# A change to a kernel

A Trainium2 kernel in Tile. Each change is traced through the code before it is run; then its result is given, and at the end why.

## The inputs

From the reference program:

~~~python
D_MODEL = 1024
BATCH = 1
SEQ = 256
DEPTH = 2
CHUNK = 64
N_META = 16
CONV_WIDTH = 31
POOL_WINDOWS = (2, 4, 8, 16)
N_POOL_GROUPS = len(POOL_WINDOWS)
POOL_GROUP = D_MODEL // N_POOL_GROUPS
D_FF = 2816
N_EXPERTS = 8
TOP_K = 2
D_FF_EXPERT = 3584
N_MIX_A = (DEPTH + 1) // 2
N_MIX_B = DEPTH // 2
N_DENSE = (DEPTH + 1) // 2
N_MOE = DEPTH // 2
RMS_EPS = 1e-6
LN_EPS = 1e-5
DEPTH_2 = 1
HEAD_DIM = 64
NSA_HEADS = 8
NSA_KV_GROUPS = 2
NSA_HPG = NSA_HEADS // NSA_KV_GROUPS
NSA_WIDTH = NSA_HEADS * HEAD_DIM
NSA_KV_WIDTH = NSA_KV_GROUPS * HEAD_DIM
CMP_LEN = 32
CMP_STRIDE = 16
CMP_HIDDEN = 2 * HEAD_DIM
SLC_BLOCK = 64
SLC_TOPN = 16
WINDOW = 512
MOBA_HEADS = 8
MOBA_WIDTH = MOBA_HEADS * HEAD_DIM
MOBA_BLOCK = 256
MOBA_TOPK = 3
TOTAL_HEADS = NSA_HEADS + MOBA_HEADS
Q_CHUNK = 32
COL_WIDTHS = (NSA_WIDTH, 6 * NSA_KV_WIDTH, 3 * NSA_HEADS, NSA_WIDTH, 3 * MOBA_WIDTH, MOBA_WIDTH, 2 * D_MODEL)
DEPTH_3 = 1
LRU_W = 256
LRU_BLOCKS = 4
LRU_BLOCK_W = LRU_W // LRU_BLOCKS
def setup_inputs(seed=0):
    out = dict(first_inputs(seed))
    for name, value in second_inputs(seed + 1).items():
        if name != "x":
            out[name + "_2"] = value
    for name, value in third_inputs(seed + 2).items():
        if name != "x":
            out[name + "_3"] = value
    return out
def setup_inputs(seed=0):
    import zlib
    import numpy as np
    out = dict(_drawn_inputs(seed))
    spreads = {}
    factors = {'cmp_pe_k_2': 8.0,
     'norm_mix_g_3': 5.151,
     'lru_ba_3': 26.22,
     'lru_bx_3': 8.0,
     'mlstm_ig_b_3': 64.0,
     'norm_ffn_g_3': 5.549,
     'final_norm_g_3': 7.673}
    for name, (base, spread) in spreads.items():
        noise = np.random.default_rng([zlib.crc32(name.encode()), seed]).standard_normal(out[name].shape)
        drawn = base * np.exp(spread * noise) if base else spread * noise
        out[name] = __import__('jax').numpy.asarray(drawn.astype(out[name].dtype))
    for name, factor in factors.items():
        out[name] = (out[name] * factor).astype(out[name].dtype)
    return out
~~~

## The kernel

This version passes the check below. Parts that the changes do not touch are left out, as marked.

~~~python
# ... lines 1 to 3 stand in the diff
import concourse.tile as tile
from concourse import mybir
F32 = mybir.dt.float32
F32R = mybir.dt.float32r
I32 = mybir.dt.int32
AF = mybir.ActivationFunctionType
OP = mybir.AluOpType
AX = mybir.AxisListType
PSUM = bass.MemoryType.PSUM
P = 128
D = 1024
KC = D // P
SEQ = 256
NMETA = 16
T0 = SEQ + NMETA
TAPS = 31
FF = 2816
NE = 8
FE = 3584
HD = 64
# ... lines 24 to 29 stand in the diff
class Kit:
    def __init__(self, ctx, tc):
        self.tc, self.nc = tc, tc.nc
        self.rows, self.pre, self.done, self.pieces, self.wide, self.turn = {}, {}, {}, 2, True, 0
        self.const = ctx.enter_context(tc.tile_pool(name="const", bufs=1, reuse_waits="tile"))
        self.bufs, self.order, self.nth = {"raw": 5, "big": 5}, ("raw",), 0
        self.rawp = ctx.enter_context(tc.tile_pool(name="rawp", bufs=1))
        self.hip = ctx.enter_context(tc.tile_pool(name="hip", bufs=3))
        self.lop = ctx.enter_context(tc.tile_pool(name="lop", bufs=2))
        self.ps = ctx.enter_context(tc.tile_pool(name="ps", bufs=1, space=PSUM))
        nc = self.nc
        jp = self.const.tile([P, P], F32, name="jp")
        nc.gpsimd.iota(jp, pattern=[[1, P]], base=0, channel_multiplier=-1,
                       allow_small_or_imprecise_dtypes=True)
        self.ident = self.const.tile([P, P], F32, name="ident")
        nc.vector.tensor_scalar(self.ident, jp, 0.0, None, op0=OP.is_equal)
        self.identr = self.const.tile([P, P], F32R, name="identr")
        nc.vector.tensor_copy(self.identr, self.ident)
        self.upper = self.const.tile([P, P], F32R, name="upper")
        nc.vector.tensor_scalar(self.upper, jp, 0.0, None, op0=OP.is_gt)
        self.jp = jp
        self.slots = self.const.tile([P, 2 * P], F32, name="slots")
        nc.gpsimd.iota(self.slots, pattern=[[1, 2 * P]], base=0, channel_multiplier=0,
# ... lines 53 to 63 left out
    def mm_tile(self, shape, name="mm"):
        self.turn = 1 - self.turn if self.wide else 0
        return self.ps.tile(shape, F32, tag=("mm", "sc")[self.turn], name=name, bufs=2)
    def sc_tile(self, shape, name="sc"):
        return self.ps.tile(shape, F32, tag="sc", name=name, bufs=2)
    def acc_tile(self, shape, name="acc"):
        return self.ps.tile(shape, F32, tag="acc", name=name, bufs=2)
    def tp_tile(self, shape, dt=F32, name="tp"):
        return self.ps.tile(shape, dt, tag="tp", name=name, bufs=2)
    def stream(self, parts, key=None, turn=False):
        if key in self.done:
            return self.done.pop(key)
        raw = self.pre.pop(key, None) if key is not None else None
        return self.parts_of(self.load(parts) if raw is None else raw, turn)
    def load(self, parts):
# ... lines 79 to 85 left out
        raw = self.raw_tile([P, a, n], self.order[self.nth % len(self.order)])
        self.nth += 1
        at = 0
        for v in parts:
            if parts[0].shape[1] == KC:
                nc.sync.dma_start(raw[:, :, at:at + v.shape[2]], v)
                at += v.shape[2]
# ... lines 93 to 99 left out
    def parts_of(self, raw, turn=False):
        nc = self.nc
        _, a, n = raw.shape
        hi = self.hip.tile([P, a, n], F32R, tag="whi", name="whi")
        lo = self.lop.tile([P, a, n], F32R, tag="wlo", name="wlo")
# ... lines 105 to 118 left out
    def mm3(self, out, lhi, llo, rhi, rlo, start, stop):
        mm = self.nc.tensor.matmul
        mm(out, lhi, rhi, start=start, stop=False)
        mm(out, lhi, rlo, start=False, stop=False)
        mm(out, llo, rhi, start=False, stop=stop)
    def split(self, hi, lo, src):
        self.nc.scalar.copy(hi, src)
        self.nc.vector.tensor_sub(lo, src, f(hi))
    def row_bcast(self, pool, vec, name):
        t = pool.tile([P, D], F32, name=name)
        self.nc.gpsimd.dma_start(t, bass.AP(tensor=vec.tensor, offset=vec.offset,
                                            ap=[[0, P], [1, D]]))
        return t
    def load_rows(self, queue, groups, vr):
        at = 0
        for _, ap in groups:
            for r0 in range(0, ap.shape[0], 16):
                r1 = min(r0 + 16, ap.shape[0])
                queue.dma_start(vr[at + r0:at + r1, 0:ap.shape[1]], ap[r0:r1])
            at += ap.shape[0]
    def load_vectors(self, name, queue, groups, vr, heat=0):
# ... lines 140 to 142 left out
        at = 0
        if any(ap.shape[1] < D for _, ap in groups):
            nc.vector.memset(vr[0:R], 0.0)
        for names, ap in groups:
            for k, n in enumerate(names):
                self.rows[n] = vec, at + k
            at += ap.shape[0]
        if queue:
            self.load_rows(queue, groups, vr)
        tp = self.tp_tile([P, KC, 64])
        if heat:
            self.heated = self.heat(self.onesr[:, None, :].to_broadcast([P, 4, P]), heat,
                                    tp.rearrange("p c r -> p (c r)"))
        for c in range(KC):
            nc.tensor.transpose(tp[:, c, 0:R], vr[0:R, c * P:(c + 1) * P], self.ident[0:R, 0:R])
        nc.vector.tensor_copy(vec, tp[:, :, 0:R])
    def v(self, name, c, k=0):
        vec, r = self.rows[name]
        return vec[:, c, r + k:r + k + 1]
    def gain_product(self, name, a, b):
        (va, ra), (vb, rb) = self.rows[a], self.rows[b]
        t = self.const.tile([P, KC, 1], F32, name=name)
        self.nc.vector.tensor_mul(t, va[:, :, ra:ra + 1], vb[:, :, rb:rb + 1])
        self.rows[name] = t, 0
    def add_square(self, pool, ss, x, c, tag="sq", bufs=2, acc=None):
        first = acc is not None and c == 0
        sq = acc if first else pool.tile(list(x.shape), F32, tag=tag, name="sq", bufs=bufs)
        self.nc.scalar.activation(sq, x, AF.Square)
        if acc is None:
# ... lines 172 to 180 left out
    def warm(self, func, after, square=False):
        junk = self.const.tile([1, 2], F32, name="warm", bufs=2)
        src = after[0:1, 0:1]
        if square:
            self.nc.scalar.activation(junk[:, 0:1], src, AF.Square)
            src = junk[:, 0:1]
        self.nc.scalar.activation(junk[:, 1:2], src, func)
    def heat(self, rhs, n, ps=None):
        ps = self.mm_tile([P, 512], name="heat") if ps is None else ps
        for _ in range(n):
            last = self.nc.tensor.matmul(ps, self.identr, rhs, start=True, stop=True)
        return last
# ... lines 193 to 198 stand in the diff
        nc = self.nc
        ss = pool.tile([P, 2], F32, name=name)
        for i in range(2):
            junk = pool.tile([P, D], F32, tag=tag, name="junk")
            nc.scalar.activation(junk, x[:, i, :], AF.Square, accum_out=ss[:, i:i + 1])
        nc.scalar.activation(ss, ss, AF.Sqrt, bias=self.eps[:, 0:1], scale=1.0 / D)
        nc.vector.reciprocal(ss, ss)
        return ss
    def row_norm_turn(self, pool, hi, lo, x, gain, tmp=None):
# ... lines 208 to 212 left out
        for c in range(KC):
            tp = self.tp_tile([P, 2 * P])
            for i in range(2):
                nc.tensor.transpose(tp[:, i * P:(i + 1) * P], xn[:, i, c * P:(c + 1) * P], self.ident)
            nc.scalar.activation(hi[:, c, :], tp, AF.Copy, scale=self.v(gain, c))
            nc.vector.scalar_tensor_tensor(lo[:, c, :], tp, self.v(gain, c), f(hi[:, c, :]),
                                           op0=OP.mult, op1=OP.subtract)
    def token_row(self, pool, s, name):
        d = pool.tile([P, 2, P], F32, tag="m", name="diag", bufs=2)
        for i in range(2):
            self.nc.vector.tensor_scalar(d[:, i, :], self.ident, s[:, i:i + 1], None, op0=OP.mult)
        ps = self.tp_tile([P, 2, P])
        self.nc.tensor.matmul(ps, self.ones, d, start=True, stop=True)
# ... lines 226 to 228 left out
    def gain_turn(self, hi, lo, x, gain):
        for c in range(KC):
            tp = self.tp_tile([P, 2 * P])
            for i in range(2):
                self.nc.tensor.transpose(tp[:, i * P:(i + 1) * P], x[:, i, c * P:(c + 1) * P], self.ident)
            self.gain_split(hi[:, c, :], lo[:, c, :], tp, gain, c)
    def proj_cols(self, w, hi, lo, n, evac, width=P, tile=None):
        whi, wlo = w
        for j in range(whi.shape[2] // width):
            ps = (tile or self.mm_tile)([P, n])
            s = slice(j * width, (j + 1) * width)
            for k in range(KC):
                self.mm3(ps[0:width], whi[:, k, s], wlo[:, k, s], hi[:, k, :], lo[:, k, :],
                         k == 0, k == KC - 1)
            evac(j, ps)
    def proj_rows(self, ws, hi, lo, evac):
        n = ws[0][0].shape[2]
        ps = [self.mm_tile([P, n], name=f"pr{i}") for i in range(2)]
        done = 0
        for whi, wlo in ws:
            for i in range(2):
                ts = slice(i * P, (i + 1) * P)
                for k in range(whi.shape[1]):
                    kk = done + k
                    self.mm3(ps[i], hi[:, kk, ts], lo[:, kk, ts], whi[:, k, :], wlo[:, k, :],
                             kk == 0, kk == KC - 1)
            done += whi.shape[1]
        for i in range(2):
            evac(i, ps[i])
    def turn_split(self, hi, lo, src, n):
        for c in range(n):
            tp = self.tp_tile([P, 2 * P])
# ... lines 261 to 263 left out
    def out_rows(self, w, hi, lo, nk, evac):
        ps = [[(self.mm_tile if i else self.acc_tile)([P, 512], name=f"po{i}{h}") for h in range(2)]
              for i in range(2)]
        for k0 in range(0, nk, 2):
            whi, wlo = self.stream(w[:, k0:k0 + 2, :])
            last = k0 + 2 == nk
            for i, h, k in (((i, h, k) for i in range(2) for h in range(2) for k in range(2)) if last else
                            ((i, h, k) for k in range(2) for i in range(2) for h in range(2))):
                ts, ns = slice(i * P, (i + 1) * P), slice(h * 512, (h + 1) * 512)
# ... lines 273 to 276 left out
def view(w):
    return w.rearrange("(k p) n -> p k n", p=P)
def first_dense(K, I, xT, r1, mixed):
    tc, nc = K.tc, K.nc
    with ExitStack() as s0:
# ... lines 282 to 319 left out
        with tc.tile_pool(name="conv", bufs=1, reuse_waits="tile") as cv:
            conformer(K, I, cv, uhi, ulo, r)
        r = main.tile([P, T0], F32, name="r2")
        with tc.tile_pool(name="ffn0", bufs=1, reuse_waits="tile") as fp:
# ... lines 324 to 352 left out
            own = [fp.tile([P, NF - KC, T0], F32R, name=f"h{n}") for n in ("hi", "lo")]
            hhi, hlo = ([o[:, k, :] for k in range(NF - KC)] + [u[:, k, :] for k in range(KC)]
                        for o, u in zip(own, (uhi, ulo)))
            WG, WU = view(I["ffn_w_gate"][0]), view(I["ffn_w_up"][0])
            gate_up_cols(K, fp, lambda t: WG[:, :, t * 256:(t + 1) * 256],
                         lambda t: WU[:, :, t * 256:(t + 1) * 256], vhi, vlo, r, hhi, hlo, T0)
            WD = view(I["ffn_w_down"][0])
            ss = K.tp_tile([P, T0], name="ss3")
            pw = [K.raw_tile([P, KC, 256], name=f"pw{n}", dt=F32R) for n in "hl"]
            K.split(*pw, K.load(I["pool_w_group"][0].rearrange("g (k p) n -> p (g k) n", p=P)))
            for t in range(4):
                pd = [K.acc_tile([P, T0], name=f"pd{j}") for j in range(2)]
                for k0 in range(0, NF, 8):
                    nk = min(8, NF - k0)
                    whi, wlo = K.stream(WD[:, k0:k0 + nk, t * 256:(t + 1) * 256])
# ... lines 368 to 378 left out
                xh, xl = (fp.tile([P, 2, T0], F32R, name=f"x{n}", bufs=2) for n in "hl")
# ... lines 380 to 390 left out
def conformer(K, I, cv, uhi, ulo, r):
# ... lines 392 to 403 left out
    def conv_tensor(c, taps=TAPS, between={}):
        pc = K.acc_tile([P, T0])
# ... lines 406 to 419 left out
    for t in range(4):
# ... lines 421 to 423 left out
        def ev_g(j, ps):
            sg = cv.tile([P, T0], F32, name="sg", bufs=2)
# ... lines 426 to 447 left out
    for c in half[2:]:
        pc = conv_tensor(c)
# ... lines 450 to 454 left out
    ps = K.mm_tile([P, T0])
    for i in half:
        nc.tensor.matmul(ps, K.mean_w, y[:, i, :], start=i == half[0], stop=i == half[-1])
    nc.scalar.activation(m0, ps, AF.Copy, scale=2.0)
    ss = K.tp_tile([P, T0], name="ssy")
    def about_mean(c, *args):
        pc = conv_tensor(c, *args)
# ... lines 462 to 477 left out
    about_mean(7, TAPS, {PC: lambda: [K.add_square(cv, ss, y[:, i, :], i, tag="sg") for i in half],
                         3 * PC: lambda: [add(c) for c in (4, 2, 3)]})
    add(7)
    K.heat(K.onesr[:, None, :].to_broadcast([P, 4, P]), 34)
# ... lines 482 to 487 left out
    K.warm(AF.Silu, var)
    rs = cv.tile([P, T0], F32, tag="up", name="rs", bufs=8)
    for c in range(KC):
        nc.vector.tensor_sub(y[:, c, :], y[:, c, :], dm)
    nc.vector.reciprocal(rs, var)
    for c in range(KC):
        nc.vector.tensor_mul(y[:, c, :], y[:, c, :], rs)
        nc.scalar.activation(y[:, c, :], y[:, c, :], AF.Silu, bias=K.v("ln_b", c), scale=K.v("ln_g", c))
        K.split(uhi[:, c, :], ulo[:, c, :], y[:, c, :])
def gate_up_cols(K, pool, wg_of, wu_of, uhi, ulo, r, hhi, hlo, n):
    nc = K.nc
    for t in range(FF // 256):
        wg = K.stream(wg_of(t))
        wu = K.stream(wu_of(t))
        sg = {}
        def ev_g(j, ps):
            s = pool.tile([P, n], F32, name="sgl", bufs=2)
            if r is None:
                nc.scalar.activation(s, ps, AF.Silu)
            else:
                nc.vector.tensor_mul(s, ps, r)
                nc.scalar.activation(s, s, AF.Silu)
            sg[j] = s
        def ev_u(j, ps):
            h = pool.tile([P, n], F32, name="hid", bufs=2)
            nc.vector.tensor_mul(h, ps, sg[j])
            if r is not None:
                nc.vector.tensor_mul(h, h, r)
            K.split(hhi[2 * t + j], hlo[2 * t + j], h)
        K.proj_cols(wg, uhi, ulo, n, ev_g)
        K.proj_cols(wu, uhi, ulo, n, ev_u)
def first_pool(K, xT, mixed, r):
    tc, nc = K.tc, K.nc
    with tc.tile_pool(name="pool", bufs=1, reuse_waits="tile") as pp:
        z = pp.tile([P, KC, NMETA + T0], F32, name="z")
        nc.gpsimd.memset(z[:, :, 0:NMETA], 0.0)
        for g in (0, 1, 3, 2):
            cs = slice(2 * g, 2 * g + 2)
            (nc.gpsimd if g == 3 else nc.vector).tensor_mul(z[:, cs, NMETA:], mixed[:, cs, :],
                                                            r[:, None, :].to_broadcast([P, 2, T0]))
            if g:
                nc.gpsimd.tensor_sub(xT[:, cs, NMETA:], xT[:, cs, NMETA:], z[:, cs, 2 * NMETA:])
        for g in range(4):
            cs, w = slice(2 * g, 2 * g + 2), 2 << g
            win = pp.tile([P, 2, T0], F32, name="win", bufs=2)
            if g == 0:
                nc.vector.tensor_sub(win, z[:, cs, NMETA - 1:NMETA + T0 - 1], z[:, cs, NMETA:])
            else:
                for j in range(2):
                    nc.vector.tensor_tensor_scan(win[:, j, :], z[:, 2 * g + j, NMETA:],
                                                 z[:, 2 * g + j, NMETA - w:NMETA + T0 - w], 0.0,
# ... lines 539 to 544 stand in the diff
        tc, nc = K.tc, K.nc
        self.comb = pool.tile([P, 2, NE], F32, name="comb")
        self.slot = pool.tile([P, 2, NE], F32, name="slot")
        self.rms = pool.tile([P, 2], F32, name="rms")
        self.sq = pool.tile([P, 2, 2], F32, name="sq")
        self.e = pool.tile([P, 2, 3], F32, name="e")
        self.t = pool.tile([P, 2, NE], F32, name="tc")
        self.over = pool.tile([1, 1], I32, name="over")
# ... lines 553 to 558 stand in the diff
            pl = K.mm_tile([NE, SEQ])
            def logits(c0, c1):
                for c in range(c0, c1):
                    nc.tensor.matmul(pl, wr[:, c, :], h3T[:, c, :], start=c == 0, stop=c == KC - 1)
            def turned(h, i, ps):
                ns = slice(h * 512, (h + 1) * 512)
                for q in range(4):
                    nc.tensor.transpose(ps[:, q * P:(q + 1) * P], h3T[:, 4 * h + q, i * P:(i + 1) * P], K.ident)
                nc.scalar.copy(self.xhi[:, i, ns], ps)
                nc.scalar.copy(row[:, i, ns], ps)
                nc.gpsimd.tensor_sub(self.xlo[:, i, ns], row[:, i, ns], f(self.xhi[:, i, ns]))
            logits(0, 4)
            turned(0, 0, K.tp_tile([P, 512]))
            logits(4, 6)
            turned(0, 1, K.tp_tile([P, 512]))
            logits(6, 8)
            LT = tmp.tile([NE, SEQ], F32, name="LT")
            nc.vector.tensor_copy(LT, pl)
            L = K.mm_tile([P, 2, NE])
            for i in range(2):
                nc.tensor.transpose(L[:, i, :], LT[:, i * P:(i + 1) * P], K.ident[0:NE, 0:NE])
            for i in range(2):
                turned(1, i, K.acc_tile([P, 512]))
            K.heat(self.xhi[:, 1, 0:512], HEAT2)
            self.choose(tmp, L, i8)
            for i in range(2):
                for h in range(2):
                    junk = tmp.tile([P, 512], F32, name="junk", bufs=2)
                    nc.scalar.activation(junk, row[:, i, h * 512:(h + 1) * 512], AF.Square,
                                         accum_out=self.sq[:, i, h:h + 1])
    def choose(self, tmp, L, i8):
        K = self.K
        nc = K.nc
        m = self.pool.tile([P, 2, 2], F32, name="m")
        ix = tmp.tile([P, 2, 2], F32, name="ix")
        oh = [self.pool.tile([P, 2, NE], F32, name=f"oh{k}") for k in range(2)]
        L2 = tmp.tile([P, 2, NE], F32, name="L2")
        t = tmp.tile([P, 2, NE], F32, name="t")
        cur = L
        for k in range(2):
            nc.vector.tensor_reduce(m[:, k, :], cur, axis=AX.X, op=OP.max)
            mb = m[:, k, :][:, :, None].to_broadcast([P, 2, NE])
            nc.vector.tensor_tensor(t, cur, mb, op=OP.is_lt)
            nc.vector.scalar_tensor_tensor(t, t, float(2 * NE), i8, op0=OP.mult, op1=OP.add)
            nc.vector.tensor_reduce(ix[:, k, :], t, axis=AX.X, op=OP.min)
            nc.vector.tensor_tensor(oh[k], i8, ix[:, k, :][:, :, None].to_broadcast([P, 2, NE]),
                                    op=OP.is_equal)
            if k == 0:
                nc.vector.scalar_tensor_tensor(L2, oh[0], -3e38, L, op0=OP.mult, op1=OP.add)
                cur = L2
        M = self.pool.tile([P, 2, NE], F32R, name="M")
        nc.vector.tensor_add(M, oh[0], oh[1])
        pp = K.mm_tile([P, 2, NE])
        nc.tensor.matmul(pp, K.upper, M, start=True, stop=False)
        nc.tensor.matmul(pp[:, 1, :], K.onesr, M[:, 0, :], start=False, stop=True)
# ... lines 614 to 625 stand in the diff
        nc.vector.tensor_add(self.rms, self.sq[:, :, 0], self.sq[:, :, 1])
        nc.scalar.activation(self.rms, self.rms, AF.Sqrt, bias=K.eps[:, 0:1], scale=1.0 / D)
        nc.vector.reciprocal(self.rms, self.rms)
        nc.vector.tensor_sub(e[:, :, 0], m[:, 1, :], m[:, 0, :])
        nc.vector.tensor_mul(e[:, :, 0], e[:, :, 0], self.rms)
        nc.scalar.activation(e[:, :, 0], e[:, :, 0], AF.Exp)
        nc.vector.tensor_scalar(e[:, :, 2], e[:, :, 0], 1.0, None, op0=OP.add)
        nc.vector.reciprocal(e[:, :, 1], e[:, :, 2])
        nc.vector.tensor_mul(e[:, :, 2], e[:, :, 0], e[:, :, 1])
# ... lines 635 to 652 stand in the diff
            for src in (self.xhi, self.xlo):
# ... lines 654 to 660 stand in the diff
                with K.tc.issue_after(last.ins):
                    self.combine()
            rp = K.tp_tile([P, 2])
            for j in range(2):
                for i in range(2):
# ... lines 666 to 680 stand in the diff
                n = 2048 // w
                for name, W in (("g", WG), ("u", WU)):
                    for k0 in range(0, KC, n):
                        yield (e, name, b, k0), W[:, k0:k0 + n, at:at + w]
            if b:
# ... lines 686 to 702 stand in the diff
                return
            n = views[key].shape[1] // 2
            for k in (0, n):
                part = views[key][:, k:k + n, :]
                raw = K.raw_tile([P, n, part.shape[2]], "more")
                parts = K.raw_tile([P, 2, n, part.shape[2]], "more", name="parts", dt=F32R)
                hi, lo = parts[:, 0], parts[:, 1]
                nc.sync.dma_start(raw, part)
                nc.scalar.copy(hi, raw)
                nc.vector.tensor_sub(lo, raw, f(hi))
                yield k, n, hi, lo
        def run_down(d):
            for b, hh, hl in d:
                for q0 in range(0, 4, 2):
                    for q, h, w in ((at + i, h, (whi[:, i], wlo[:, i])) for at, n, whi, wlo in tile_of("d", b + q0)
                                    for i in range(n) for h in range(2)):
# ... lines 719 to 725 stand in the diff
            for n in "gu":
                ps = pgu[n] = [K.mm_tile([P, 512]) for _ in halves]
                for k0 in range(0, KC, 2048 // width):
                    for k, hi, lo in ((k0 + at + i, whi[:, i, :], wlo[:, i, :])
# ... lines 730 to 741 stand in the diff
            K.pieces = 1
            if b == len(BLOCKS) - 1:
                then()
            if down is not None:
# ... lines 746 to 751 stand in the diff
                hh = pool.tile([P, 512], F32R, name="mhh", bufs=2)
                hl = pool.tile([P, 512], F32R, name="mhl", bufs=2)
                K.split(hh, hl, tp)
                down.append((start // P + 4 * h, hh, hl))
        run_down(down)
        for h in range(2):
            ns = slice(h * 512, (h + 1) * 512)
            yh = pool.tile([P, 512], F32R, tag="mhh", name="yh", bufs=2)
            yl = pool.tile([P, 512], F32R, tag="mhl", name="yl", bufs=2)
            K.split(yh, yl, py[h])
# ... lines 762 to 777 stand in the diff
    nc.scalar.dma_start(wr, view(I["moe_w_router"][0]))
    for c in range(KC):
        nc.gpsimd.tensor_scalar(wr[:, c, :], wr[:, c, :], K.v("ffn1", c), None, op0=OP.mult)
    i8 = pool.tile([P, 2, NE], F32, name="i8")
    nc.gpsimd.iota(i8, pattern=[[0, 2], [1, NE]], base=0, channel_multiplier=0,
                   allow_small_or_imprecise_dtypes=True)
    return wr, i8
def first_moe(K, I, h3T, row, router, routed, ahead, cap=P):
    tc, nc = K.tc, K.nc
    with ExitStack() as s0:
        pool = s0.enter_context(tc.tile_pool(name="moe", bufs=1, reuse_waits="tile"))
        K.more, K.bufs["more"] = s0.enter_context(tc.tile_pool(name="more", bufs=1, reuse_waits="tile")), 2
        moe = Moe(K, I, pool, h3T, row, *router, K.slots)
        routed()
        K.order, K.nth = TURNS, 0
        with tc.tile_pool(name="moe_a", bufs=1, reuse_waits="tile") as work:
            for n, (key, part) in enumerate(islice(moe.tiles(0), TURNS.index("more"))):
# ... lines 795 to 805 stand in the diff
def second_loads(I):
    W = view(I["w_in_2"][0])
    return [[W[:, :, 0:128], W[:, :, 256:384]], [W[:, :, 128:256], W[:, :, 384:512]],
            W[:, :, 512:768], [W[:, :, 768:896], W[:, :, 1024:1152]]]
def second_block(K, I, x, rows):
    tc, nc = K.tc, K.nc
    W = view(I["w_in_2"][0])
    sl = slopes()
    with ExitStack() as s0:
        b2 = s0.enter_context(tc.tile_pool(name="b2", bufs=1, reuse_waits="tile"))
        uhi = K.raw_tile([P, KC, SEQ], name="uhi", dt=F32R)
        ulo = K.raw_tile([P, KC, SEQ], name="ulo", dt=F32R)
        first = second_loads(I)
        w = K.stream(first[0], "b20", turn=True)
        K.gain_turn(uhi, ulo, x, "fpre2")
        st = b2.tile([P, 2, 2], F32, name="st")
        g = K.rows["gfin_row"]
# ... lines 823 to 825 left out
        for n, t in enumerate((x, xg)):
            for i in range(2):
                junk = b2.tile([P, D], F32, tag="vr", name="junk")
                nc.scalar.activation(junk, t[:, i, :], AF.Square, scale=D ** -0.5, accum_out=st[:, n, i:i + 1])
        nc.vector.tensor_scalar(st[:, 0], st[:, 0], 1e-6, None, op0=OP.add)
        nc.vector.scalar_tensor_tensor(st[:, 1], st[:, 0], 1e-6, st[:, 1], op0=OP.mult, op1=OP.add)
        nc.scalar.activation(st, st, AF.Sqrt)
        known = nc.vector.reciprocal(st, st)
        s = st[:, 1]
# ... lines 835 to 837 left out
        def cols(c0, out, scale, n=2):
            K.proj_cols(K.stream(W[:, :, c0:c0 + n * P]), uhi, ulo, SEQ,
                        lambda j, ps: nc.vector.tensor_mul(out(j), ps, scale))
        qa = b2.tile([P, 4, SEQ], F32, tag="qa", name="qa")
        for t in range(2):
            if t:
                with tc.issue_after(known.ins):
                    w = K.stream(first[1], "b21", turn=True)
            K.proj_cols(w, uhi, ulo, SEQ, lambda j, ps: nc.vector.tensor_mul(qa[:, 2 * t + j, :], ps, sb8))
        kv = b2.tile([P, 2, SEQ], F32, tag="kb", name="kv")
        with tc.issue_after(known.ins):
            w = K.stream(first[2], "b22", turn=True)
# ... lines 850 to 853 left out
        K.proj_cols(K.stream(first[3], "b23"), uhi, ulo, SEQ,
                    lambda j, ps: nc.vector.tensor_mul(kT[:, j, :], ps, sb))
        for i in range(2):
            nc.vector.tensor_scalar(x[:, i, :], xg[:, i, :], st[:, 0, i:i + 1], None, op0=OP.mult)
        dm = b2.tile([P, 3 * P], F32, name="dm")
        nc.gpsimd.iota(dm[:, P:], pattern=[[-1, SEQ]], base=P, channel_multiplier=1,
                       allow_small_or_imprecise_dtypes=True)
        nc.gpsimd.affine_select(out=dm[:, P:], in_=dm[:, P:], pattern=[[-1, SEQ]], base=P,
# ... lines 862 to 869 left out
        K.wide = False
# ... lines 871 to 928 left out
        ys.append([b2.tile([P, 4, SEQ], F32R, tag=t, name=f"yb{t}") for t in ("qa", "vr")])
# ... lines 930 to 935 left out
        sg = [K.raw_tile([P, 8, SEQ], name=f"sg{b}") for b in range(2)]
# ... lines 937 to 943 left out
        for b, n in enumerate(("w_branch_a_2", "w_branch_b_2")):
            for t in range(2):
                whi, wlo = K.stream(view(I[n][0])[:, :, t * 512:(t + 1) * 512])
# ... lines 947 to 958 left out
        K.wide = True
        g = K.row_bcast(rows, I["norm_post_2"][0], "g")
        K.warm(AF.Sqrt, sg[1][:, 0, :], square=True)
        rs = b2.tile([P, 2, 3], F32, name="rso")
        r = b2.tile([P, 2, D], F32, tag="y0", name="r")
        def ev_out(i, h, ps):
            ns = slice(h * 512, (h + 1) * 512)
# ... lines 966 to 968 left out
            if h:
# ... lines 970 to 972 left out
                for h in range(2):
                    ns = slice(h * 512, (h + 1) * 512)
# ... lines 975 to 977 left out
def rows_of(K, W, c0, uhi, ulo, evac, n=512):
    step = 2048 // n
    K.proj_rows([K.stream(W[:, k:k + step, c0:c0 + n]) for k in range(0, KC, step)], uhi, ulo, evac)
def compress(K, I, b2, kv, kc, vblk):
# ... lines 982 to 985 left out
    for b, n in enumerate("kv"):
        src = I[f"cmp_w1_{n}_2"][0].rearrange("l d e -> d l e")
# ... lines 988 to 993 left out
    tp = K.tp_tile([P, 32])
# ... lines 995 to 998 left out
    for b in range(2):
        bs = slice(b * HD, (b + 1) * HD)
        for g in range(2):
            kg = kv[bs, g, :]
            src = bass.AP(tensor=kg.tensor, offset=kg.offset, ap=[list(kg.ap[0]), [1, 32], [16, 15]])
# ... lines 1004 to 1015 left out
    tp = K.tp_tile([P, 2, 2, 16])
# ... lines 1017 to 1019 left out
    hv = b2.tile([P, 4, 2, 16], F32, name="hv")
# ... lines 1021 to 1030 left out
    nc.gpsimd.iota(own, pattern=[[16, 2], [32, 4], [1, 16]], base=0, channel_multiplier=-1,
                   allow_small_or_imprecise_dtypes=True)
# ... lines 1033 to 1040 left out
    nc.gpsimd.iota(dist, pattern=[[P, 2], [-16, 15]], base=-31, channel_multiplier=1,
                   allow_small_or_imprecise_dtypes=True)
# ... lines 1043 to 1046 left out
    p = b2.tile([P, 2, 4, 2, 16], F32, name="pc")
# ... lines 1048 to 1059 left out
    nc.vector.tensor_reduce(m, pv, axis=AX.X, op=OP.max)
# ... lines 1061 to 1065 left out
    nc.vector.tensor_reduce(m, pv, axis=AX.X, op=OP.add)
# ... lines 1067 to 1073 left out
    tp = K.tp_tile([P, 2, P])
# ... lines 1075 to 1077 left out
def attend(K, b2, dm, po, sl, qk, v, gate, start, stop):
# ... lines 1079 to 1084 left out
        ps = K.sc_tile([P, 3 * P])
# ... lines 1086 to 1088 left out
    tiles = (slice(0, P), slice(P, 3 * P))
# ... lines 1090 to 1101 left out
        tp = K.tp_tile([P, 3 * P])
# ... lines 1103 to 1117 left out
def third_mix(K, I, x):
    tc, nc = K.tc, K.nc
    W = view(I["w_in_3"][0])
    with ExitStack() as s0:
# ... lines 1122 to 1132 left out
        def cols(c0, out, scale, n=256, width=P, w=None):
            K.proj_cols(w or K.stream(W[:, :, c0:c0 + n]), uhi, ulo, SEQ,
                        lambda j, ps: nc.vector.tensor_mul(out(j), ps[0:width], scale[0:width]), width)
# ... lines 1136 to 1161 left out
        K.wide = False
# ... lines 1163 to 1172 left out
        ys = [[b3.tile([P, 2, SEQ], F32R, name=f"y{n}{b}") for n in "hl"] for b in range(3)]
# ... lines 1174 to 1184 left out
        rows_of(K, W, 2056, uhi, ulo, ev_sv, n=256)
# ... lines 1186 to 1192 left out
        sg = [K.raw_tile([P, 8, SEQ], name=f"sg{b}") for b in range(3)]
# ... lines 1194 to 1200 left out
        for b in (1, 2, 0):
            whi, wlo = K.stream(view(I[("w_out_lru_3", "w_out_mlstm_3", "w_out_sb_3")[b]][0]))
# ... lines 1203 to 1214 left out
        K.wide = True
        K.warm(AF.Sqrt, sg[0][:, 0, :], square=True)
        K.out_rows(view(I["w_o_3"][0]), mhi, mlo, KC, lambda i, h, ps: add_half(nc, x, i, h, ps, 0.5))
def add_half(nc, x, i, h, ps, scale):
    ns = slice(h * 512, (h + 1) * 512)
# ... lines 1220 to 1259 left out
        ps = K.sc_tile([P, 2, 2 * P])
# ... lines 1261 to 1263 left out
        ps = K.sc_tile([P, 2, P])
# ... lines 1265 to 1272 left out
def mlstm(K, I, pool, causal, qk, gio, mv, mo, y):
# ... lines 1274 to 1280 left out
    nc.vector.tensor_scalar(upto, K.jp, 0.0, None, op0=OP.is_ge)
    tp = K.tp_tile([P, 2, 8])
# ... lines 1283 to 1298 left out
    tp = K.tp_tile([4, SEQ])
# ... lines 1300 to 1305 left out
    tp = K.tp_tile([P, 2, 4])
# ... lines 1307 to 1326 left out
        ps = K.sc_tile([P, 3 * P])
# ... lines 1328 to 1334 left out
    for i in range(2):
# ... lines 1336 to 1341 left out
        hv = hb[:, i, :].rearrange("p (h d) -> p h d", h=4)
# ... lines 1343 to 1388 left out
def third_ffn(K, I, x, out, rows):
    tc, nc = K.tc, K.nc
    with tc.tile_pool(name="ffn3", bufs=1, reuse_waits="tile") as fp:
# ... lines 1392 to 1406 left out
        def ev(i, h, ps):
            add_half(nc, x, i, h, ps, 1.0)
            ns = slice(h * 512, (h + 1) * 512)
# ... lines 1410 to 1425 left out
def body(tc, I, out):
    nc = tc.nc
    with ExitStack() as ctx:
        K = Kit(ctx, tc)
        cols = ctx.enter_context(ExitStack())
        cp = cols.enter_context(tc.tile_pool(name="cols", bufs=1, side="right"))
# ... lines 1432 to 1435 left out
        cp = cols.enter_context(tc.tile_pool(name="cols2", bufs=1, side="right", reuse_waits="tile"))
        router = router_weights(K, I, cp)
        first_pool(K, xT, mixed, r1)
        rows = ctx.enter_context(tc.tile_pool(name="rows", bufs=1, reuse_waits="tile"))
        row = rows.tile([P, 2, D], F32, name="row")
        def ahead():
            K.order = ("raw",)
            K.rows["gfin_row"] = K.row_bcast(rows, I["final_norm_g"], "g")
            for k, parts in enumerate(second_loads(I)):
                K.pre[f"b2{k}"] = K.load(parts)
# ... lines 1446 to 1464 left out
    arrays, I = {}, {}
# ... lines 1466 to 1468 left out
        I[name] = nc.dram_tensor(f"in_{name}_dram", a.shape, mybir.dt.from_np(a.dtype),
                                 kind="ExternalInput").ap()
# ... lines 1471 to 1475 left out
~~~

## The check

Each version is built for the chip and then run in the instruction-level simulator with its race detector on. The run must end, and the outputs must be finite and agree with the reference within bounds. A version can fail by a data race, a semaphore race, a deadlock, NaN or inf, wrong values, a read of memory that it has not written, or a refusal by the build. The simulator fills memory that was never written with NaN and refuses most reads of bytes that still belong to an earlier tile. Tile gives a tile its slot at its first write; tiles of one tag take their slots in the order in which the code first writes them, while other ready work may be reordered; a deadlock over slots is found when the kernel is built.

## Change 1, to the kernel above

~~~diff
--- before.py
+++ after.py
@@ -1,3 +1,4 @@
+from collections import namedtuple
 from contextlib import ExitStack
 from itertools import islice
 import concourse.bass as bass
@@ -24,6 +25,7 @@
 BIG = 1e30
 TURNS = ("raw", "big") * 5 + ("more",) * 2
 BLOCKS = ((0, 1024), (1024, 1024), (2048, 1024), (3072, 512))
+HALF, FEW = 64, 3
 HEAT0, HEAT1, HEAT2 = 10, 34, 8
 def f(x):
     return x.bitcast(F32)
@@ -193,6 +195,8 @@
     def gain_split(self, hi, lo, src, gain, c):
         g = self.v(gain, c)
         inst = self.nc.scalar.activation(hi, src, AF.Copy, scale=g)
+        if lo is None:
+            return inst
         self.nc.vector.scalar_tensor_tensor(lo, src, g, f(hi), op0=OP.mult, op1=OP.subtract)
         return inst
     def row_rstd(self, pool, x, name="rr", tag="junk"):
@@ -539,6 +543,7 @@
                                                  op0=OP.add, op1=OP.subtract)
             nc.vector.scalar_tensor_tensor(xT[:, cs, NMETA:], win[:, :, NMETA:], 1.0 / w, xT[:, cs, NMETA:],
                                            op0=OP.mult, op1=OP.add)
+Expert = namedtuple("Expert", "few number key slot comb")
 class Moe:
     def __init__(self, K, I, pool, h3T, row, wr, i8, slots):
         self.K, self.I, self.pool, self.row = K, I, pool, row
@@ -553,6 +558,14 @@
         self.xhi = pool.tile([P, 2, D], F32R, name="xhi")
         self.xlo = pool.tile([P, 2, D], F32R, name="xlo")
         self.iota = slots
+        self.iota2 = pool.tile([P, P], F32, name="iota2")
+        for y in range(2):
+            nc.vector.tensor_copy(self.iota2[:, y * HALF:(y + 1) * HALF], slots[:, 0:HALF])
+        self.cnt = pool.tile([P, NE], F32, name="cnt")
+        self.past = pool.tile([P, 2, NE], F32, name="past")
+        self.rank = pool.tile([P, NE - 1, NE - 1], F32, name="rank")
+        self.by_rank = {n: pool.tile([P, 2, NE - 1], F32, name=f"{n}r") for n in ("slot", "comb")}
+        self.order = pool.tile([1, NE - 1], I32, name="order")
         with ExitStack() as s:
             tmp = s.enter_context(tc.tile_pool(name="route", bufs=1, reuse_waits="tile"))
             K.heat(K.onesr[:, None, :].to_broadcast([P, 4, P]), HEAT1)
@@ -614,12 +627,41 @@
         nc.vector.tensor_scalar(t, f(M), 1.0, -4.0 * SEQ, op0=OP.subtract, op1=OP.mult)
         nc.vector.tensor_add(self.slot, pp[:, 0:2, :], t)
         self.m, self.oh = m, oh
-        mx = tmp.tile([P, 1], F32, name="mx")
         pc = K.tp_tile([P, NE])
         for i in range(2):
             nc.tensor.matmul(pc, K.onesr, M[:, i, :], start=i == 0, stop=i == 1)
-        nc.vector.tensor_reduce(mx, pc, axis=AX.X, op=OP.max)
-        nc.vector.tensor_copy(self.over, mx[0:1, :])
+        nc.vector.tensor_copy(self.cnt, pc)
+        self.i8 = i8
+    def sort(self):
+        nc, N = self.K.nc, NE - 1
+        t = self.pool.tile([P, N, N], F32, name="sort")
+        u = self.pool.tile([P, NE], F32, name="sortu")
+        v = self.pool.tile([P, NE], F32, name="sortv")
+        i8 = self.i8[:, 0, :]
+        rows = lambda x: x[:, :, None].to_broadcast([P, N, N])
+        cols = lambda x: x[:, None, :].to_broadcast([P, N, N])
+        nc.vector.scalar_tensor_tensor(u, self.cnt, float(NE), i8, op0=OP.mult, op1=OP.subtract)
+        nc.vector.tensor_tensor(t, cols(u[:, 1:NE]), rows(u[:, 1:NE]), op=OP.is_lt)
+        nc.vector.memset(v[:, 0:1], float(N))
+        nc.vector.tensor_reduce(v[:, 1:NE], t, axis=AX.X, op=OP.add)
+        nc.vector.tensor_tensor(self.rank, cols(v[:, 1:NE]), rows(i8[:, 0:N]), op=OP.is_equal)
+        nc.vector.tensor_tensor(t, self.rank, cols(i8[:, 1:NE]), op=OP.mult)
+        nc.vector.tensor_reduce(u[:, 1:NE], t, axis=AX.X, op=OP.add)
+        nc.vector.tensor_copy(self.order, u[0:1, 1:NE])
+        self.ranked("slot", self.slot)
+        nc.vector.tensor_scalar(v, v, float(FEW) - 0.5, None, op0=OP.is_lt)
+        nc.vector.tensor_scalar(v, v, float(HALF - P), float(P), op0=OP.mult, op1=OP.add)
+        nc.vector.tensor_tensor(self.past, self.slot, v[:, None, :].to_broadcast([P, 2, NE]), op=OP.subtract)
+        nc.vector.tensor_sub(v, self.cnt, v)
+        nc.vector.tensor_reduce(u[:, 0:1], v, axis=AX.X, op=OP.max)
+        nc.vector.tensor_scalar(u[:, 0:1], u[:, 0:1], 0.0, None, op0=OP.max)
+        nc.vector.tensor_copy(self.over, u[0:1, 0:1])
+    def ranked(self, name, src):
+        nc, N = self.K.nc, NE - 1
+        t = self.pool.tile([P, N, N], F32, name="sort")
+        for i in range(2):
+            nc.vector.tensor_tensor(t, self.rank, src[:, i, 1:NE][:, None, :].to_broadcast([P, N, N]), op=OP.mult)
+            nc.vector.tensor_reduce(self.by_rank[name][:, i, :], t, axis=AX.X, op=OP.add)
     def combine(self):
         K, nc, m, oh = self.K, self.K.nc, self.m, self.oh
         e, t = self.e, self.t
@@ -635,18 +677,20 @@
         nc.vector.tensor_mul(self.comb, oh[0], e[:, :, 1][:, :, None].to_broadcast([P, 2, NE]))
         nc.vector.tensor_mul(t, oh[1], e[:, :, 2][:, :, None].to_broadcast([P, 2, NE]))
         nc.vector.tensor_add(self.comb, self.comb, t)
-    def pair(self, pool, e0, base):
+        self.ranked("comb", self.comb)
+    def pair(self, pool, two, base=0, first=False):
         K = self.K
         nc = K.nc
-        first = e0 == 0
+        few = two[1].few
         sel = self.pool.tile([P, 2, 2 * P], F32R, name="sel")
-        selT = pool.tile([P, 2, SEQ], F32R, name="selT", bufs=2)
+        turned = {}
         gh = pool.tile([P, KC, 2 * P], F32R, name="gh", bufs=1)
         gl = pool.tile([P, KC, 2 * P], F32R, name="gl", bufs=1)
         for i in range(2):
             for j in range(2):
-                nc.vector.tensor_scalar(sel[:, i, j * P:(j + 1) * P], self.iota[:, base:base + P],
-                                        self.slot[:, i, e0 + j:e0 + j + 1], None, op0=OP.is_equal)
+                nc.vector.tensor_scalar(sel[:, i, j * P:(j + 1) * P],
+                                        self.iota2 if two[j].few else self.iota[:, base:base + P],
+                                        two[j].slot(i), None, op0=OP.is_equal)
         for c in range(KC):
             cs = slice(c * P, (c + 1) * P)
             ps = (K.acc_tile if first and c % 2 else K.tp_tile)([P, 2 * P])
@@ -654,7 +698,13 @@
                 for i in range(2):
                     nc.tensor.matmul(ps, src[:, i, cs], sel[:, i, :], start=src is self.xhi and i == 0,
                                      stop=src is self.xlo and i == 1)
-            last = K.gain_split(gh[:, c, :], gl[:, c, :], ps, "ffn1", c)
+            if few:
+                last = K.gain_split(gh[:, c, 0:P + HALF], None, ps[:, 0:P + HALF], "ffn1", c)
+                for at, n, out in ((0, P, gl[:, c, 0:P]), (P, HALF, gh[:, c, P + HALF:])):
+                    nc.vector.scalar_tensor_tensor(out, ps[:, at:at + n], K.v("ffn1", c), f(gh[:, c, at:at + n]),
+                                                   op0=OP.mult, op1=OP.subtract)
+            else:
+                last = K.gain_split(gh[:, c, :], gl[:, c, :], ps, "ffn1", c)
         rs = pool.tile([P, 2], F32, name="rs", bufs=2)
         def finish():
             if first:
@@ -666,15 +716,23 @@
                     nc.tensor.matmul(rp[:, j:j + 1], f(sel[:, i, j * P:(j + 1) * P]), self.rms[:, i:i + 1],
                                      start=i == 0, stop=i == 1)
             nc.vector.tensor_copy(rs, rp)
+            if few:
+                fold = pool.tile([P, HALF], F32, name="foldr", bufs=1)
+                turned["fold"] = fold
+                nc.vector.tensor_scalar(fold, K.ident[:, 0:HALF], rs[:, 1:2], None, op0=OP.mult)
+                nc.vector.scalar_tensor_tensor(fold, K.ident[:, HALF:P], rs[:, 1:2], fold, op0=OP.mult, op1=OP.add)
             tp = K.tp_tile([P, 2, SEQ], F32R)
             for j in range(2):
                 for i in range(2):
                     nc.tensor.transpose(tp[:, j, i * P:(i + 1) * P], sel[:, i, j * P:(j + 1) * P], K.identr)
-            nc.vector.tensor_copy(selT, f(tp))
-        return gh, gl, selT, rs, finish
-    def tiles(self, e):
+            turned["sel"] = pool.tile([P, 2, SEQ], F32R, name="selT", bufs=1)
+            nc.vector.tensor_copy(turned["sel"], f(tp))
+        return gh, gl, turned, rs, finish
+    def tiles(self, e, key=None):
         I = self.I
-        WG, WU, WD = (view(I[n][0, e]) for n in ("moe_w_gate", "moe_w_up", "moe_w_down"))
+        WG, WU, WD = (I[n][0, bass.ds(e, 1)].rearrange("o (k p) n -> p (o k) n", p=P)
+                      for n in ("moe_w_gate", "moe_w_up", "moe_w_down"))
+        e = e if key is None else key
         for b in range(len(BLOCKS) + 1):
             if b < len(BLOCKS):
                 at, w = BLOCKS[b]
@@ -686,17 +744,23 @@
                 at, w = BLOCKS[b - 1]
                 for q0 in range(at // P, (at + w) // P, 2):
                     yield (e, "d", q0), WD[:, q0:q0 + 2, :]
-    def expert(self, pool, e, j, gathered, then):
+    def expert(self, pool, e, j, gathered, then, first=False):
         K = self.K
         nc = K.nc
-        gh, gl, selT, rs, finish = gathered
+        gh, gl, turned, rs, finish = gathered
         r = rs[:, j:j + 1]
         js = slice(j * P, (j + 1) * P)
         py = [K.acc_tile([P, 512], name=f"py{h}") for h in range(2)]
         down = None
-        views = dict(self.tiles(e))
+        views = dict(self.tiles(e.number, e.key))
+        def mm(out, hi, lo, whi, wlo, start, stop):
+            if e.few:
+                nc.tensor.matmul(out, hi, whi, start=start, stop=False)
+                nc.tensor.matmul(out, hi, wlo, start=False, stop=stop)
+            else:
+                K.mm3(out, hi, lo, whi, wlo, start, stop)
         def tile_of(*key):
-            key = e, *key
+            key = e.key, *key
             if not self.narrow:
                 whi, wlo = K.stream(views[key], key)
                 yield 0, whi.shape[1], whi, wlo
@@ -719,7 +783,7 @@
                         k = b + q0 + q
                         qs = slice((q0 + q) * P, (q0 + q + 1) * P)
                         ns = slice(h * 512, (h + 1) * 512)
-                        K.mm3(py[h], hh[:, qs], hl[:, qs], w[0][:, ns], w[1][:, ns], k == 0, k == FE // P - 1)
+                        mm(py[h], hh[:, qs], None if e.few else hl[:, qs], w[0][:, ns], w[1][:, ns], k == 0, k == FE // P - 1)
         for b, (start, width) in enumerate(BLOCKS):
             pgu = {}
             halves = range(width // 512)
@@ -730,12 +794,18 @@
                                       for at, m, whi, wlo in tile_of(n, b, k0) for i in range(m)):
                         for h in halves:
                             ns = slice(h * 512, (h + 1) * 512)
-                            K.mm3(ps[h], gh[:, k, js], gl[:, k, js], hi[:, ns], lo[:, ns], k == 0, k == KC - 1)
+                            mm(ps[h], gh[:, k, js], gl[:, k, js], hi[:, ns], lo[:, ns], k == 0, k == KC - 1)
             if b == j == 0:
                 finish()
             sgs = []
             for h in halves:
                 sg = pool.tile([P, 512], F32, name="msg", bufs=2)
+                if e.few:
+                    su = pool.tile([P, 512], F32, tag="mhl", name="msu", bufs=2)
+                    nc.scalar.copy(sg, pgu["g"][h])
+                    nc.vector.tensor_copy(su, pgu["u"][h])
+                    sgs.append((sg, su))
+                    continue
                 nc.scalar.activation(sg, pgu["g"][h], AF.Silu, scale=r)
                 nc.vector.scalar_tensor_tensor(sg, pgu["u"][h], r, sg, op0=OP.mult, op1=OP.mult)
                 sgs.append(sg)
@@ -746,6 +816,20 @@
                 run_down(down)
             down = []
             for h in halves:
+                if e.few:
+                    tp = K.tp_tile([P, 2, 4 * HALF])
+                    for y in range(2):
+                        for q in range(4):
+                            nc.tensor.matmul(tp[:, y, q * HALF:(q + 1) * HALF], sgs[h][y][:, q * P:(q + 1) * P],
+                                             turned["fold"], start=True, stop=True)
+                    st = sgs[h][0][:, 0:4 * HALF]
+                    nc.scalar.activation(st, tp[:, 0, :], AF.Silu)
+                    nc.vector.tensor_mul(st, st, tp[:, 1, :])
+                    hh = pool.tile([P, 512], F32R, name="mhh", bufs=2)
+                    hv = hh.rearrange("p (q x s) -> p q x s", q=4, x=2)
+                    K.split(hv[:, :, 0, :], hv[:, :, 1, :], st.rearrange("p (q s) -> p q s", q=4))
+                    down.append((start // P + 4 * h, hh, None))
+                    continue
                 tp = K.tp_tile([P, 512])
                 for q in range(4):
                     nc.tensor.transpose(tp[:, q * P:(q + 1) * P], sgs[h][:, q * P:(q + 1) * P], K.ident)
@@ -762,16 +846,35 @@
             for i in range(2):
                 ts = slice(i * P, (i + 1) * P)
                 ps = K.tp_tile([P, 512])
-                nc.tensor.matmul(ps, selT[:, j, ts], yh, start=True, stop=False)
-                nc.tensor.matmul(ps, selT[:, j, ts], yl, start=False, stop=True)
-                nc.vector.scalar_tensor_tensor(self.row[:, i, ns], ps, self.comb[:, i, e:e + 1],
+                nc.tensor.matmul(ps, turned["sel"][:, j, ts], yh, start=True, stop=False)
+                nc.tensor.matmul(ps, turned["sel"][:, j, ts], yl, start=False, stop=True)
+                nc.vector.scalar_tensor_tensor(self.row[:, i, ns], ps, e.comb(i),
                                                self.row[:, i, ns], op0=OP.mult, op1=OP.add)
-    def run(self, pool, base, narrow=False):
-        self.narrow = narrow
-        cur = [self.pair(pool, 0, base)]
-        for e in range(NE):
-            more = e % 2 and e + 1 < NE
-            self.expert(pool, e, e % 2, cur[-1], lambda: more and cur.append(self.pair(pool, e + 1, base)))
+    def run(self, pool):
+        self.narrow = False
+        numbers = [None] * (NE - 1)
+        def expert(q, few):
+            return Expert(few, numbers[q], f"r{q}", lambda i: self.by_rank["slot"][:, i, q:q + 1],
+                          lambda i: self.by_rank["comb"][:, i, q:q + 1])
+        self.sort()
+        for q in range(NE - 1):
+            numbers[q] = self.K.nc.values_load(self.order[0:1, q:q + 1], engines=(mybir.EngineType.SP,),
+                                               min_val=1, max_val=NE - 1)
+        turns = [self.fixed(0, self.slot)]
+        for q, few in ((0, True), (3, False), (1, True), (4, False), (2, True), (5, False), (6, False)):
+            turns.append(expert(q, few))
+        self.go(pool, turns, 0, True)
+    def fixed(self, e, slot):
+        return Expert(False, e, e, lambda i: slot[:, i, e:e + 1], lambda i: self.comb[:, i, e:e + 1])
+    def run_past(self, pool, base):
+        self.narrow = True
+        self.go(pool, [self.fixed(e, self.past) for e in range(NE)], base, False)
+    def go(self, pool, turns, base, first):
+        cur = [self.pair(pool, turns[0:2], base, first)]
+        for n, e in enumerate(turns):
+            more = n % 2 and n + 1 < NE
+            self.expert(pool, e, n % 2, cur[-1],
+                        lambda: more and cur.append(self.pair(pool, turns[n + 1:n + 3], base)))
 def router_weights(K, I, pool):
     nc = K.nc
     wr = pool.tile([P, KC, NE], F32, name="wr")
@@ -795,11 +898,12 @@
                 K.pre[key] = K.load(part)
                 if n < 2:
                     K.done[key] = K.parts_of(K.pre.pop(key))
+            moe.run(work)
             most = nc.values_load(moe.over[0:1, 0:1], min_val=0, max_val=SEQ)
-            with tc.If(most > cap):
-                moe.run(work, P, narrow=True)
-            moe.run(work, 0)
-        ahead()
+            ahead()
+            for base in (0, P):
+                with tc.If(most > base):
+                    moe.run_past(work, base)
     K.pieces = 2
 def slopes():
     return [float(2.0 ** (-8.0 * i / 16)) for i in range(1, 17)]
~~~

### Trace

1. Hunks in order.
- Import `namedtuple`; constants `HALF, FEW = 64, 3`.
- `gain_split` returns early when `lo is None`.
- `Expert` tuple. New tiles in pool "moe": `iota2`, `cnt`, `past`, `rank`, `by_rank`, `order`.
- `choose` drops `mx`, keeps `cnt`, and saves `self.i8`. New `sort` and `ranked` share tag "sort".
- `combine` ends with `ranked("comb")`.
- `pair` takes two Experts. A few-expert packs hi and lo in one 128-column block. `selT` moves to `finish` with bufs 1; new `foldr`.
- `tiles` indexes experts by `bass.ds(e, 1)`.
- `expert` gains the few path: `su` on tag "mhl", a fold matmul, `hh` as hi/lo halves.
- `run` is split into `run`, `run_past`, `fixed`, `go`.
- `first_moe` runs the main pass first, then `ahead()`, then two `If`s.

2. Is the sort right? `u = cnt*8 - i8`, all exact small integers, distinct because i8 differs. `t[row, col] = u[col] < u[row]`, and its sum over col gives an ascending rank 0..6 for experts 1..7. `v[:, 0:1]` is memset to 7.0 before v is read whole. `rank[r, e] = (v[e] == r)`; times i8 and summed it gives the expert at rank r, in 1..7, matching `min_val=1, max_val=NE - 1`. `by_rank["slot"]` picks `src[:, i, 1:NE]` by the same matrix. `u[:, 1:NE]` is overwritten only after its last use as a key. Every tile is written before it is read.

3. Tag "sort" has one slot. `sort` last reads its t in the reduce that precedes `tensor_copy(self.order, ...)`, and `ranked` makes its tile afterwards. The later `ranked("comb")` comes after that one's last reduce. No cycle.

4. Are any tokens lost or taken twice? v becomes 64 where rank < 2.5, else 128; expert 0 with 7 gets 128. `past = slot - v`. A main-pass expert takes slots 0..127 from `iota[:, 0:P]`, or 0..63 through `iota2`. Past slots start at 0, while tokens already done are negative and match no iota. Unrouted tokens sit near 1024 - 64, outside 0..255. The largest overflow is 256 - 64 = 192, covered by bases 0 and 128. `over` is max(cnt - v, 0), so `most > 0` and `most > 128` are the right tests.

5. Turn order: `[0, r0 few, r3, r1 few, r4, r2 few, r5, r6]`. Eight entries; the few ones are at odd positions, so `few = two[1].few` and j = 1 agree. Last pair: neither is few, so `gain_split` is full. The few ranks 0, 1, 2 are exactly those with v = 64.

6. The few gather. `iota2` repeats 0..63 twice, so sel columns 128+s and 192+s both pick slot s. hi goes to `gh[:, c, 0:192]`. The loop writes `gl[:, c, 0:128]` for j = 0 and `gh[:, c, 192:256]` = lo for j = 1, from `ps[:, 128:192]`. The j = 1 expert reads `gh[:, k, 128:256]` = [hi | lo], and its `gl` slice is passed but not used by `mm`. Rows 0..63 and 64..127 of pgu then hold the hi and lo products with both weight parts.

7. Does the fold restore the sum? `fold[p, s]` is rs at p = s and at p = 64 + s; rs is equal there because both sel columns match. The matmul of `sgs[h][y][:, 128 columns]` with fold gives [128, 64], already turned and scaled. tp is `[P, 2, 256]` F32 = 2048 bytes, one bank. Eight `start=True` groups share it, but each is one matmul on its own columns. The Trainium skill's PSUM page says such a start clears bits and not data, so earlier columns survive.

8. `st` overlays sg. Silu writes it after the y = 0 matmuls have read it, a write-after-read that Tile tracks. `hv` splits hh as q, x, s, so each 128-column piece is [hi 64 | lo 64]. The down product leaves partial rows in py, and `turned["sel"]` has ones at both s and 64 + s, so the scatter adds them. The operands agree: sg and fold both F32, hh and weights both F32R. No GpSimd operand touches PSUM.

9. Slots of "mhl" and "mhh", 2 each. First few block: su0 and su1 need the previous expert's yl tiles, released by scatter matmuls already written. Its hh tiles go into `down`; block 1 writes su, then `run_down(down)` frees hh, then new hh are written. In the last block (512 wide) there is one su and one hh. yl comes after the final fold. su is released by fold matmuls that wait on nothing later. No cycle.

10. One-slot `selT` and `foldr`. The second pair's `finish` runs in its j = 0 expert at b = 0, after the previous pair's j = 1 expert has written its final scatter and folds. `gh` of the next pair is made in `then()`, after the last gate/up matmuls. Each wait points backwards.

11. Prefetch keys. `moe.tiles(0)` yields `(0, "g", 0, 0)` and so on; `fixed(0, ...)` has key 0, so they match. Ranked experts use "r0".. and load fresh. The queue for row slices in `load` lies in omitted lines; `values_load` gives the register to SP only, and the printed `load` branch uses `nc.sync`. SP waits there for `order`, written by VectorE from routing data that needs no later SP load.

12. Rms and comb in the past pass: `first` is False there, but the main pass always ran `combine` in its first `finish`. `last` is still a ScalarE instruction in the few path.

13. `ahead()` now precedes the Ifs. It fills raw tiles that live across them; the narrow path uses only tag "more" and ignores `K.pre`, so it neither needs nor consumes those tiles.

14. Space: "moe" grows by about 1.3 KiB. "moe_a" loses a 2 KiB selT and gains 256 bytes. The net falls.

15. Is `self.i8` still alive in `sort`? It sits in "cols2", and `routed()` runs between `Moe(...)` and `moe.run`. The body of `routed` is omitted; if it closes that pool, sort reads i8 late. The printed order puts sort before any first write of a "moe_a" tile, and Tile's release depends on all accessors, so the bytes would not yet be reused. No printed line closes the pool, so this stays an open risk.

16. Weighing: arithmetic, slots, keys and bounds agree. The riskiest new accesses are the late i8 read, left by an unseen line, and the packed `gh` lo columns, closed by the write to `gh[:, c, P + HALF:]` before any gate matmul. The forecast is a pass, with a refusal or stale read through i8 as the main alternative.

Verdict before the run: it passes the check (chance of passing: 70 in 100).

### Result

The version passed the check.

## Why change 1 passed

A near version produced NaN or inf:

~~~text
NonfiniteError: dt.float32@Z_31836_set:[[1536, 128], [1, 768]]_acted has 18 nonfinite elements, 0.018310546875%
~~~

From that version to this one (the hunks that bear on the fault; 7 others are left out):

~~~diff
--- before.py
+++ after.py
@@ -559,5 +559,5 @@
         self.xlo = pool.tile([P, 2, D], F32R, name="xlo")
         self.iota = slots
-        self.iota2 = K.jp
+        self.iota2 = pool.tile([P, P], F32, name="iota2")
         for y in range(2):
             nc.vector.tensor_copy(self.iota2[:, y * HALF:(y + 1) * HALF], slots[:, 0:HALF])
~~~

The easiest break was the doubled slot table. Few experts compare slots with `self.iota2`, filled by two copies of `slots[:, 0:HALF]`. The line that keeps it right is `self.iota2 = pool.tile([P, P], F32, name="iota2")`, a tile of its own.

In the near version `self.iota2 = K.jp`, so the copies overwrite the kit's index-difference matrix with 0..63 twice. Every value is then at least 0. Later `mlstm` still reads it: `nc.vector.tensor_scalar(upto, K.jp, 0.0, None, op0=OP.is_ge)` gives all ones instead of a triangle. Tile orders that read after the overwrite, so no race is reported.

The message counts 18 nonfinite elements in an access of 128 by 768, which is 18/98304, its 0.0183 percent. It names no source line. Likely an activation downstream of the overwritten `K.jp` overflowed; the lines between are left out. The deciding rule comes from the code: a constant with a later reader must not be overwritten.

The remaining risks close too: `past = slot - v` starts the leftovers at 0, and the packed lo columns are written through `gh[:, c, P + HALF:]` before the gate matmuls.

On a chip. No chip run of this version is shown, and a pass in the simulator leaves that open.

The trace in hindsight. The forecast was right. Steps 4 to 7 carried it, closing slot coverage, packing and fold. None asked whether `iota2` shares storage with a constant read later, the risk that the near version shows.

Step 4 is false in "The largest overflow is 256 - 64 = 192". A few expert ranks at most third smallest of seven, so five experts have at least its count and 5c is at most 512: c is at most 102, overflow 38. A full-width expert reaches 256 - 128 = 128, so the largest is 128. The cover still holds.

Steps 11 and 15 rested on left-out lines. The pass settles the `i8` doubt for this check.

To carry over. When a change fills a table in place, check that the tile is its own and not an alias of a shared constant, by searching every later reader of that constant, here `K.jp`.
